# A change to a kernel

A Trainium2 kernel in raw Bass. Each change is traced through the code before it is run; then its result is given, and at the end why.

## The inputs

From the reference program:

~~~python
D_MODEL = 1024
BATCH = 1
SEQ = 1024
DEPTH = 2
RMS_EPS = 1e-5
CONV_WIDTH = 4
MLSTM_HEADS = 4
MLSTM_DH = D_MODEL // (2 * MLSTM_HEADS)
MLSTM_W = MLSTM_HEADS * MLSTM_DH
MLSTM_CHUNK = 64
DIFF_HEADS = 4
DIFF_DH = D_MODEL // (4 * DIFF_HEADS)
DIFF_DV = 2 * DIFF_DH
DIFF_QK_W = DIFF_HEADS * DIFF_DH
DIFF_W = DIFF_HEADS * DIFF_DV
Q_BLOCK = 128
AB_SPLITS = (2 * MLSTM_W, MLSTM_W, MLSTM_W, MLSTM_HEADS, MLSTM_HEADS,
             2 * DIFF_QK_W, 2 * DIFF_QK_W, DIFF_W)
AB_IN = sum(AB_SPLITS)
AB_OUT_IN = MLSTM_W + DIFF_W
SSM_INNER = 2 * D_MODEL
SSM_HEADDIM = 64
SSM_HEADS = SSM_INNER // SSM_HEADDIM
SSM_STATE = 128
SSM_GROUPS = 8
SSM_HPG = SSM_HEADS // SSM_GROUPS
SSM_CONV_CH = SSM_INNER + 2 * SSM_GROUPS * SSM_STATE
SSM_IN = SSM_INNER + SSM_CONV_CH + SSM_HEADS
SSM_CHUNK = 64
D_FF = 4 * D_MODEL
kernel_name = "hybrid_mlstm_diffattn_mamba2"
~~~

The reference program's inputs, by name, type and shape:

~~~text
x: float32 [1, 1024, 1024]
norm_mix_g: float32 [2, 1024]
norm_mlp_g: float32 [2, 1024]
ab_w_in: float32 [1, 1024, 3592]
ab_conv_w: float32 [1, 4, 1024]
ab_conv_b: float32 [1, 1024]
ab_i_bias: float32 [1, 4]
ab_f_bias: float32 [1, 4]
ab_mnorm_g: float32 [1, 512]
ab_lam_q1: float32 [1, 64]
ab_lam_k1: float32 [1, 64]
ab_lam_q2: float32 [1, 64]
ab_lam_k2: float32 [1, 64]
ab_dnorm_g: float32 [1, 512]
ab_w_out: float32 [1, 1024, 1024]
ssm_w_in: float32 [1, 1024, 6176]
ssm_conv_w: float32 [1, 4, 4096]
ssm_conv_b: float32 [1, 4096]
ssm_dt_bias: float32 [1, 32]
ssm_a_log: float32 [1, 32]
ssm_d: float32 [1, 32]
ssm_norm_g: float32 [1, 2048]
ssm_w_out: float32 [1, 2048, 1024]
mlp_w1: float32 [2, 1024, 4096]
mlp_w2: float32 [2, 4096, 1024]
final_g: float32 [1024]
~~~

## The kernel

This version passes the check below. Parts that the changes do not touch are left out, as marked.

~~~python
from contextlib import ExitStack, contextmanager
import numpy as np
import concourse.bass as bass
from concourse import mybir
F32 = mybir.dt.float32
F32R = mybir.dt.float32r
ALU = mybir.AluOpType
ACT = mybir.ActivationFunctionType
AX = mybir.AxisListType
P = 128
HALF = 512
D = 1024
T = 1024
KD = D // P
NC = T // P
EPS = 1e-5
FF = 4 * D
FB = 4 * P
N_FB = FF // FB
MH, DH = 4, 128
AH, AD = 4, 64
G, HPG, SP_, NS = 8, 4, 64, 128
SH = G * HPG
INNER = SH * SP_
GW = HPG * SP_
NEG = -1.0e30
LEAST = -3.4e38
TINY = 1.0e-30
SLOPE = 0.25
LAM_INIT = 0.8 - 0.6
class Silent:
    def _take(self, *a, **k):
        return self
# ... lines 34 to 38 left out
    def __init__(self, engine):
        self.e = engine
        self.base, self.rel, self.per, self.i = {}, {}, None, None
    def next(self, sem, by=1):
        key = sem.name
        self.rel[key] = self.rel.get(key, 0) + by
        value = self.base.get(key, 0) + self.rel[key]
        if self.i is not None:
            value = self.i * self.per[key] + value
        return value
    def skip(self, sem, by=1):
        self.rel[sem.name] = self.rel.get(sem.name, 0) + by
    def loop(self, n, body):
        engine, base = self.e, self.base
# ... lines 53 to 63 left out
def trunk(nc, x, norm_mix_g, norm_mlp_g, ab_w_in, ab_conv_w, ab_conv_b, ab_i_bias, ab_f_bias,
# ... lines 65 to 67 left out
    with ExitStack() as ctx:
        def sb(name, shape, dt=F32):
            return ctx.enter_context(nc.sbuf_tensor(name, shape, dt))
        def sem(name):
            return ctx.enter_context(nc.semaphore(name))
        X = sb("X", [P, KD, T])
        HH = sb("HH", [P, KD, T], F32R)
        HL = sb("HL", [P, KD, T], F32R)
# ... lines 76 to 80 left out
        R = sb("R", [P, T])
# ... lines 82 to 84 left out
        rstd = sb("rstd", [P, NC])
        conv_w = sb("conv_w", [P, 4, 2 * MH])
        conv_b = sb("conv_b", [P, 2 * MH])
        gate_bias = sb("gate_bias", [36, 1])
        mnorm = sb("mnorm", [P, MH])
# ... lines 90 to 102 left out
        ab_rows = nc.dram_tensor("ab_rows", [2, MH, T], F32).ap()
# ... lines 104 to 110 left out
        ssm_rows = nc.dram_tensor("ssm_rows", [2, SH, T], F32).ap()
        ssm_last = nc.dram_tensor("ssm_last", [SH, NC], F32).ap()
        ssm_at = phases.index("ssm") if "ssm" in phases else 0
        UNITS = 14
        with nc.sbuf_tensor("scratch", [P, UNITS * T], F32) as scratch:
            pass
        with nc.sbuf_tensor("below_z_lo", [P, (UNITS - 4) * T], F32), nc.sbuf_tensor("z_lo", [P, 4, T], F32R) as z_lo:
            pass
        def cut(k, n=1):
            return scratch[:, k * T:(k + n) * T]
        pair = [ctx.enter_context(nc.psum_tensor(f"pair{k}", [P, 2, HALF], F32)) for k in range(4)]
# ... lines 122 to 126 left out
        dve_done, act_done, pool_done = (sem(f"{n}_done") for n in ("dve", "act", "pool"))
# ... lines 128 to 157 left out
        conv_ready = sem("conv_ready")
        conv_summed = sem("conv_summed")
        decay_exp = sem("decay_exp")
        decay_ready = sem("decay_ready")
# ... lines 162 to 203 left out
        scores_ready = sem("scores_ready")
# ... lines 205 to 236 left out
        def load_unit(t, slot, dst, src):
            t.e.wait_ge(w_split[slot], t.next(w_split[slot]))
            t.e.sem_inc(begun, 1)
            t.e.dma_start(dst, src).then_inc(w_loaded[slot], 16)
        def split_unit(t, slot):
            t.e.wait_ge(w_loaded[slot], t.next(w_loaded[slot], 16))
            t.e.wait_ge(unit_done[slot], t.next(unit_done[slot]))
            t.e.sem_inc(begun, 1)
            t.e.tensor_copy(w_hi[:, slot, :], w_raw[:, slot, :]).then_inc(pool_done, 1)
            t.e.wait_ge(pool_done, t.next(pool_done))
            t.e.tensor_tensor(w_lo[:, slot, :], w_raw[:, slot, :], w_hi[:, slot, :].bitcast(F32),
                              ALU.subtract).then_inc(w_split[slot], 1)
        def products(t, ps, m, slot, col, rhs_hi, rhs_lo, first, last):
            for w, r in ((w_hi, rhs_hi), (w_hi, rhs_lo), (w_lo, rhs_hi)):
                for n in range(2):
                    ins = t.e.matmul(ps[0:m, n, :], w[:, slot, col:col + m], r[:, n * HALF:(n + 1) * HALF],
                                     start=first and w is w_hi and r is rhs_hi,
                                     stop=last and w is w_lo)
            return ins
        def project(t, slot, ks=range(KD), fresh=False):
            if 0 in ks:
                t.e.wait_ge(w_split[slot], t.next(w_split[slot]))
                t.e.wait_ge(pair_free[slot], t.next(pair_free[slot]))
            for k in ks:
                if fresh:
                    t.e.wait_ge(low_ready, t.next(low_ready))
                ins = products(t, pair[slot], P, slot, k * P, HH[:, k, :], HL[:, k, :], k == 0, k == KD - 1)
            if KD - 1 in ks:
                ins.then_inc(unit_done[slot], 1)
        def flat(ap):
            return ap.rearrange("p a n -> p (a n)")
        x_in = cut(0, 2).rearrange("p (b n) -> p b n", b=2)
        def sp_x(t):
            def body(i):
                for b in range(2):
                    t.e.wait_ge(x_read[b], t.next(x_read[b]))
                    t.e.dma_start(x_in[:, b, :], x[0, bass.ds(i * 2 * P + b * P, P), :]).then_inc(x_loaded[b], 16)
            t.loop(NC // 2, body)
        def pe_x(t):
            t.e.wait_ge(const_ready, t.next(const_ready))
            def body(i):
                for b in range(2):
                    t.e.wait_ge(x_loaded[b], t.next(x_loaded[b], 16))
                    t.e.wait_ge(pair_free[b], t.next(pair_free[b]))
                    for k in range(KD):
                        ins = t.e.transpose(pair[b][:, k // 4, k % 4 * P:(k % 4 + 1) * P],
                                            x_in[:, b, k * P:(k + 1) * P], ident[:, :])
                    ins.then_inc(turned_done[b], 1)
            t.loop(NC // 2, body)
        def act_x(t):
            def body(i):
                for b in range(2):
                    t.e.wait_ge(turned_done[b], t.next(turned_done[b]))
                    t.e.sem_inc(x_read[b], 1)
                    t.e.activation(X[:, :, bass.ds(i * 2 * P + b * P, P)],
                                   pair[b][:, :, :].rearrange("p a (c n) -> p (a c) n", n=P),
                                   ACT.Copy).then_inc(pair_free[b], 1)
            t.loop(NC // 2, body)
            t.e.drain().then_inc(resid_ready, 1)
        squares = cut(0, 2).rearrange("p (b n) -> p b n", b=2)
        square_sum = cut(2)
        def act_norm(t, which, power=-0.5):
            for k in range(KD):
                t.e.wait_ge(x_tile_ready, t.next(x_tile_ready))
                t.e.activation(HH[:, k, :], X[:, k, :], ACT.Copy,
                               scale=gains[:, which, k:k + 1]).then_inc(high_ready, 1)
                t.e.wait_ge(sq_used, t.next(sq_used))
                t.e.activation(squares[:, k % 2, :], X[:, k, :], ACT.Square).then_inc(sq_ready, 1)
            t.e.wait_ge(norm_sum, t.next(norm_sum))
            t.e.activation(R[:, :], flat(pair[3]), ACT.Ln, scale=1.0 / D, bias=eps_col[:, 0:1]).then_inc(act_done, 1)
            t.e.wait_ge(act_done, t.next(act_done))
            t.e.sem_inc(pair_free[3], 1)
            t.e.activation(R[:, :], R[:, :], ACT.Exp, scale=power).then_inc(r_ready, 1)
        def norm_tile(t, which, k):
# ... lines 311 to 315 left out
            if k == 0:
                t.e.tensor_copy(square_sum, squares[:, 0, :]).then_inc(dve_done, 1)
                t.e.wait_ge(dve_done, t.next(dve_done))
            else:
                t.e.tensor_tensor(square_sum, square_sum, squares[:, k % 2, :], ALU.add).then_inc(dve_done, 1)
                t.e.wait_ge(dve_done, t.next(dve_done))
# ... lines 322 to 324 left out
        def add_tile(t, k, p, norm):
            if norm is None:
                t.e.tensor_tensor(X[:, k, :], X[:, k, :], flat(pair[p]), ALU.add).then_inc(pair_free[p], 1)
            else:
                t.e.tensor_tensor(X[:, k, :], X[:, k, :], flat(pair[p]), ALU.add).then_inc(dve_done, 1)
                t.e.wait_ge(dve_done, t.next(dve_done))
                t.e.sem_inc(pair_free[p], 1)
                t.e.sem_inc(x_tile_ready, 1)
                if k > 0:
                    norm_tile(t, norm, k - 1)
                if k == KD - 1:
                    norm_tile(t, norm, k)
        def pe_first_unit(t):
            project(t, 0, fresh=True)
            t.e.wait_ge(sum_ready, t.next(sum_ready))
            t.e.wait_ge(pair_free[3], t.next(pair_free[3]))
            for n in range(2):
                ins = t.e.matmul(pair[3][:, n, :], ones[:, :], square_sum[:, n * HALF:(n + 1) * HALF],
                                 start=True, stop=True)
            ins.then_inc(norm_sum, 1)
        z = cut(3, 2).rearrange("p (b n) -> p b n", b=2)
        def sp_mlp(t, l):
            w1 = mlp_w1[l].rearrange("(k p) n -> p k n", p=P)
            w2 = mlp_w2[l].rearrange("(k p) n -> p k n", p=P)
            def body(i):
                for j in range(4):
                    load_unit(t, j % 2, w_raw[:, j % 2, :].rearrange("p (k n) -> p k n", k=KD),
                              w1[:, :, bass.ds(i * FB + j * P, P)])
                for j in range(4):
                    load_unit(t, j % 2, w_raw[:, j % 2, :].rearrange("p (k n) -> p k n", k=4),
                              w2[:, bass.ds(i * 4, 4), j * 2 * P:(j + 1) * 2 * P])
            t.loop(N_FB, body)
        def pool_units(t, n, slots):
            def body(i):
                for s in slots:
                    split_unit(t, s)
            t.loop(n, body)
        Z_LATE = [(m, k) for m in range(2) for k in range(3)] + [(0, 3), (1, 3)]
        Z_IN_TURN = [(m, k) for m in range(2) for k in range(4)]
        def mlp_pair(j, m):
            return j % 2 + 2 * (1 - m)
        def pe_mlp(t):
            def body(i, first):
                for j in range(1 if first else 0, 4):
                    project(t, j % 2)
                for j in range(4):
                    t.e.wait_ge(w_split[j % 2], t.next(w_split[j % 2]))
                    for m, k in Z_IN_TURN if j else Z_LATE:
                        p = mlp_pair(j, m)
                        if k == 0:
                            t.e.wait_ge(pair_free[p], t.next(pair_free[p]))
                        if j == 0 and m == 0:
                            t.e.wait_ge(z_low, t.next(z_low))
                        ins = products(t, pair[p], P, j % 2, k * 2 * P + m * P, z_hi[:, k, :],
                                       z_lo[:, k, :], k == 0, k == 3)
                        if k == 3:
                            ins.then_inc(unit_done[j % 2] if m else part_done[p], 1)
            body(0, True)
            t.loop(N_FB - 1, lambda i: body(i, False))
        def dve_mlp(t, norm):
            t.e.wait_ge(r_ready, t.next(r_ready))
            def body(i, norm):
# ... lines 387 to 396 left out
                for j in range(4):
                    for m in range(2):
                        p = mlp_pair(j, m)
                        if m:
                            t.e.wait_ge(unit_done[j % 2], t.next(unit_done[j % 2]))
                        else:
                            t.e.wait_ge(part_done[p], t.next(part_done[p]))
                        add_tile(t, 2 * j + m, p, norm)
            t.loop(N_FB - 1, lambda i: body(i, None))
            body(N_FB - 1, norm)
        def act_mlp(t):
            def body(i):
                for j in range(4):
                    t.e.wait_ge(z_ready, t.next(z_ready))
                    t.e.activation(z[:, j % 2, :], z[:, j % 2, :], ACT.Square).then_inc(act_done, 1)
                    t.e.wait_ge(act_done, t.next(act_done))
                    t.e.activation(z_hi[:, j, :], z[:, j % 2, :], ACT.Copy).then_inc(z_high, 1)
            t.loop(N_FB, body)
        C_MQ, C_MK, C_MV, C_MO = 0, MH * DH, 2 * MH * DH, 3 * MH * DH
        C_MI, C_MF = 4 * MH * DH, 4 * MH * DH + MH
        C_DQ = C_MF + MH
        C_DK, C_DV = C_DQ + 2 * AH * AD, C_DQ + 4 * AH * AD
        AB_UNITS = (C_DQ, C_DK, C_DV, C_MQ, C_MK, C_MV, C_MO)
# ... lines 420 to 425 left out
        o_t = cut(6)
        conv_y, conv_th = cut(7), cut(8)
        mq, mk = cut(9), cut(10)
        v_tok = cut(4).rearrange("p (c e) -> p c e", c=NC)
        kw_tok = cut(12).rearrange("p (c e) -> p c e", c=NC)
        c_all = conv_th.rearrange("p (c e) -> p c e", c=NC)
        h_tok = conv_y.rearrange("p (c e) -> p c e", c=NC)
        o_gate = mk
        hm_t = mq
        gate_raw = cut(13)[:, 0:KD * 36].rearrange("p (k n) -> p k n", k=KD)
        lam_rows = cut(12)[:, 0:4 * AD].rearrange("p (a n) -> p a n", a=4)
        def pair_chunks(p):
            return pair[p][:, :, :].rearrange("p a (c n) -> p (a c) n", n=P)
        def chunks(ap):
            return ap.rearrange("p (c n) -> p c n", c=NC)
        def turned(p, c):
            return pair[p][:, c // 4, c % 4 * P:(c % 4 + 1) * P]
        def act_ab_small(t):
            w = ab_w_in[0].rearrange("(k p) n -> p k n", p=P)
            col = dict(allow_slow_non_contiguous=True)
            t.e.wait_ge(ab_zeroed, t.next(ab_zeroed))
            for dst, src in (
                    (gate_raw[:, :, 0:MH], w[:, :, C_MI:C_MI + MH]),
                    (gate_raw[:, :, 32:32 + MH], w[:, :, C_MF:C_MF + MH]),
                    (conv_w[:, :, :], ab_conv_w[0].rearrange("j (m p) -> p j m", p=P)),
                    (conv_b[:, :], ab_conv_b[0].rearrange("(m p) -> p m", p=P)),
                    (gate_bias[0:MH, :], ab_i_bias[0].rearrange("(p a) -> p a", a=1)),
                    (gate_bias[32:32 + MH, :], ab_f_bias[0].rearrange("(p a) -> p a", a=1)),
# ... lines 454 to 458 left out
                    (lam_rows[:, 3, :], ab_lam_k2.to_broadcast([P, AD]))):
                t.e.dma_start(dst, src, **(col if len(dst.shape) == 3 or dst.shape[1] <= 8 else {})
                              ).then_inc(ab_small, 16)
        AB_SMALL = 12 * 16
# ... lines 463 to 465 left out
        def pe_gates(t):
            t.e.wait_ge(gate_split, t.next(gate_split))
            t.e.wait_ge(pair_free[2], t.next(pair_free[2]))
            M = 32 + MH
            for k in range(KD):
                for w, r in ((gate_hi, HH), (gate_hi, HL), (gate_lo, HH)):
                    for n in range(2):
                        ins = t.e.matmul(pair[2][0:M, n, :], w[:, k, :], r[:, k, n * HALF:(n + 1) * HALF],
                                         start=(k == 0 and w is gate_hi and r is HH),
                                         stop=(k == KD - 1 and w is gate_lo))
            ins.then_inc(gates_done, 1)
        def pe_gate_cols(t):
            t.e.wait_ge(rows_turn, t.next(rows_turn))
            t.e.wait_ge(pair_free[1], t.next(pair_free[1]))
            for q, row in enumerate((row_g, row_w, row_m)):
                for c in range(NC):
                    at = (q * NC + c) * MH
                    ins = t.e.transpose(pair[1][:, 0, at:at + MH], row[0:MH, c * P:(c + 1) * P], ident[0:MH, 0:MH])
            ins.then_inc(rows_turned, 1)
        def dve_gates(t):
# ... lines 486 to 488 left out
            t.e.tensor_tensor(gate_lo[:, :, :], gate_raw[:, :, :], gate_hi[:, :, :].bitcast(F32),
                              ALU.subtract).then_inc(gate_split, 1)
            t.e.tensor_scalar(conv_w[:, :, :], conv_w[:, :, :], 0.5, None, ALU.mult).then_inc(dve_done, 1)
            t.e.wait_ge(dve_done, t.next(dve_done))
            t.e.tensor_scalar(conv_b[:, :], conv_b[:, :], 0.5, None, ALU.mult).then_inc(dve_done, 1)
            t.e.wait_ge(dve_done, t.next(dve_done))
            t.e.tensor_scalar(mnorm[:, :], mnorm[:, :], 0.5, None, ALU.mult).then_inc(dve_done, 1)
# ... lines 496 to 598 left out
        def width(qb):
            return (qb + 1) * P
        def halves(qb):
            return (width(qb) + HALF - 1) // HALF
        def pe_scores(t, qb, m):
            t.e.wait_ge(pair_free[2], t.next(pair_free[2]))
            part = slice(m * AD, (m + 1) * AD)
            for n in range(halves(qb)):
                w = min(HALF, width(qb) - n * HALF)
                ins = t.e.matmul(pair[2][:, n, 0:w], qd[part, qb * P:(qb + 1) * P],
                                 kd[part, n * HALF:n * HALF + w], start=True, stop=True)
            ins.then_inc(scores_ready, 1)
        def pe_turn_probs(t, qb, n):
            if n == 0:
                t.e.wait_ge(probs_ready, t.next(probs_ready))
                t.e.wait_ge(pair_free[3], t.next(pair_free[3]))
            else:
                t.e.wait_ge(probs_t_ready, t.next(probs_t_ready))
            for kb in range(4 * n, min(4 * n + 4, qb + 1)):
                ins = t.e.transpose(pair[3][:, 0, kb % 4 * P:(kb % 4 + 1) * P],
                                    prob[qb % 2][1][:, kb * P:(kb + 1) * P], ident[:, :])
            ins.then_inc(probs_turned, 1)
        def pe_values(t, qb):
            t.e.wait_ge(probs_t_ready, t.next(probs_t_ready))
            for kb in range(qb + 1):
                ins = t.e.matmul(pair[3][:, 1, 0:P], vd[:, kb, :], prob_t[:, kb * P:(kb + 1) * P],
                                 start=(kb == 0), stop=(kb == qb))
            ins.then_inc(values_ready, 1)
        def dve_scores(t, qb, m):
            w, b = width(qb), qb % 2
            t.e.wait_ge(scores_ready, t.next(scores_ready))
            if m == 1 and qb >= 2:
                for _ in range(halves(qb - 2)):
                    t.e.wait_ge(probs_turned, t.next(probs_turned))
            t.e.sem_inc(begun, 1)
            t.e.tensor_tensor_reduce(prob[b][m][:, 0:w], flat(pair[2])[:, 0:w], bias_dist[:, T - w:T], 1.0,
                                     LEAST, ALU.add, ALU.max, stat[:, b, m:m + 1]).then_inc(dve_done, 1)
            t.e.wait_ge(dve_done, t.next(dve_done))
            t.e.sem_inc(pair_free[2], 1)
            t.e.tensor_scalar(stat[:, b, m:m + 1], stat[:, b, m:m + 1], -1.0, None, ALU.mult).then_inc(max_ready, 1)
        def dve_probs(t, qb):
            w, b = width(qb), qb % 2
            for m in range(2):
                t.e.wait_ge(exp_ready, t.next(exp_ready))
            t.e.reciprocal(stat[:, b, 4:6], stat[:, b, 2:4]).then_inc(dve_done, 1)
            t.e.wait_ge(dve_done, t.next(dve_done))
            t.e.tensor_tensor(stat[:, b, 5:6], stat[:, b, 5:6], lam[:, 2:3], ALU.mult).then_inc(dve_done, 1)
            t.e.tensor_scalar(prob[b][0][:, 0:w], prob[b][0][:, 0:w], stat[:, b, 4:5], None, ALU.mult).then_inc(dve_done, 1)
            t.e.wait_ge(dve_done, t.next(dve_done, 2))
            t.e.scalar_tensor_tensor(out=prob[b][1][:, 0:w], in0=prob[b][1][:, 0:w], scalar=stat[:, b, 5:6],
                                     in1=prob[b][0][:, 0:w], op0=ALU.mult, op1=ALU.add).then_inc(probs_ready, 1)
        def act_probs(t, qb, m):
            w, b = width(qb), qb % 2
            t.e.wait_ge(max_ready, t.next(max_ready))
            t.e.activation(prob[b][m][:, 0:w], prob[b][m][:, 0:w], ACT.Exp, bias=stat[:, b, m:m + 1],
                           accum_out=stat[:, b, 2 + m:3 + m]).then_inc(exp_ready, 1)
        def act_turned(t, qb, n):
            w = min(HALF, width(qb) - n * HALF)
            t.e.wait_ge(probs_turned, t.next(probs_turned))
            t.e.activation(prob_t[:, n * HALF:n * HALF + w], pair[3][:, 0, 0:w], ACT.Copy).then_inc(probs_t_ready, 1)
        def act_values(t, qb):
            t.e.wait_ge(values_ready, t.next(values_ready))
            t.e.activation(o_t[:, qb * P:(qb + 1) * P], pair[3][:, 1, 0:P], ACT.Copy).then_inc(act_done, 1)
            t.e.wait_ge(act_done, t.next(act_done))
            t.e.sem_inc(pair_free[3], 1)
        def turn(t, p, src):
            t.e.wait_ge(pair_free[p], t.next(pair_free[p]))
            for c in range(NC):
                ins = t.e.transpose(turned(p, c), src(c), ident[:, :])
            return ins
        def scaled(t, out, s, by=1.0):
            t.e.wait_ge(unit_done[s], t.next(unit_done[s]))
            t.e.scalar_tensor_tensor(out=out, in0=flat(pair[s]), scalar=by, in1=R[:, :], op0=ALU.mult,
                                     op1=ALU.mult).then_inc(dve_done, 1)
            t.e.wait_ge(dve_done, t.next(dve_done))
            t.e.sem_inc(pair_free[s], 1)
        def nothing():
            pass
        def dve_conv_sum(t, y, s, w, m, beside=nothing):
            scaled(t, conv_in[:, 3:3 + T], s)
            t.e.sem_inc(conv_begun, 1)
            beside()
            for tap in range(3):
                if tap == 0:
                    t.e.wait_ge(conv_ready, t.next(conv_ready))
                else:
                    t.e.wait_ge(dve_done, t.next(dve_done))
                ins = t.e.scalar_tensor_tensor(out=y, in0=conv_in[:, tap:tap + T], scalar=w[:, tap, m],
                                               in1=y, op0=ALU.mult, op1=ALU.add)
                ins.then_inc(conv_summed if tap == 2 else dve_done, 1)
        def dve_conv_silu(t, out, y, th):
            t.e.wait_ge(tanh_ready, t.next(tanh_ready))
            t.e.scalar_tensor_tensor(out=out, in0=th, scalar=1.0, in1=y, op0=ALU.add, op1=ALU.mult).then_inc(dve_done, 1)
            t.e.wait_ge(dve_done, t.next(dve_done))
        def dve_conv(t, out, y, th, s, w, m, beside=nothing, late=nothing):
            dve_conv_sum(t, y, s, w, m, beside)
            late()
            dve_conv_silu(t, out, y, th)
        def act_conv_tap(t, y, w, b, m):
            t.e.wait_ge(conv_begun, t.next(conv_begun))
            t.e.activation(y, conv_in[:, 3:3 + T], ACT.Identity, scale=w[:, 3, m], bias=b[:, m]).then_inc(conv_ready, 1)
        def act_conv_tanh(t, y, th):
            t.e.wait_ge(conv_summed, t.next(conv_summed))
            t.e.activation(th, y, ACT.Tanh).then_inc(tanh_ready, 1)
        def act_conv(t, y, th, w, b, m):
            act_conv_tap(t, y, w, b, m)
            act_conv_tanh(t, y, th)
        def sp_projections(t, i, units):
            w = ab_w_in[0].rearrange("(k p) n -> p k n", p=P)
            for j, c in enumerate(units):
                load_unit(t, j % 2, w_raw[:, j % 2, :].rearrange("p (k n) -> p k n", k=KD),
                          w[:, :, bass.ds(i * P + c, P)])
        def pe_attend(t, beside):
            for qb in range(NC + 1):
                if qb < NC:
                    pe_scores(t, qb, 0)
                if qb >= 1:
                    pe_turn_probs(t, qb - 1, 0)
                if qb < NC:
                    if beside:
                        project(t, qb // 2 % 2, range(4 * (qb % 2), 4 * (qb % 2) + 2))
                    pe_scores(t, qb, 1)
                if qb >= 1 and halves(qb - 1) > 1:
                    pe_turn_probs(t, qb - 1, 1)
                if qb < NC and beside:
                    project(t, qb // 2 % 2, range(4 * (qb % 2) + 2, 4 * (qb % 2) + 4))
                if qb >= 1:
                    pe_values(t, qb - 1)
            t.e.wait_ge(o_squared, t.next(o_squared))
            t.e.wait_ge(pair_free[2], t.next(pair_free[2]))
            for n in range(2):
                ins = t.e.matmul(pair[2][:, n, :], ones[:, :], prob[0][0][:, n * HALF:(n + 1) * HALF],
                                 start=True, stop=True)
            ins.then_inc(o_sum, 1)
        def dve_unit(t, j, i):
            if j < 2:
                dve_conv(t, (mq, mk)[j], conv_y, conv_th, j % 2, conv_w, bass.ds(i + j * MH, 1))
                t.e.sem_inc(mqk_ready, 1)
            elif j == 2:
                scaled(t, conv_y, 0)
                t.e.sem_inc(mv_ready, 1)
            else:
                scaled(t, conv_in[:, 3:3 + T], 1)
                t.e.sem_inc(mo_ready, 1)
        def act_unit(t, j, i):
            if j < 2:
                act_conv(t, conv_y, conv_th, conv_w, conv_b, bass.ds(i + j * MH, 1))
        def dve_attend(t, i, beside):
            for qb in range(NC):
                dve_scores(t, qb, 0)
                if beside and qb == 6:
                    dve_unit(t, 2, i + 1)
                dve_scores(t, qb, 1)
                dve_probs(t, qb)
                if beside and qb in (2, 4):
                    dve_conv_sum(t, conv_y, qb // 2 - 1, conv_w, bass.ds(i + 1 + (qb // 2 - 1) * MH, 1))
                if beside and qb in (3, 5):
                    dve_conv_silu(t, (mq, mk)[qb // 2 - 1], conv_y, conv_th)
                    t.e.sem_inc(mqk_ready, 1)
            if beside:
                dve_unit(t, 3, i + 1)
            for _ in range(2 * halves(NC - 1)):
                t.e.wait_ge(probs_turned, t.next(probs_turned))
            t.e.tensor_scalar(bias_dist, bias_dist, SLOPE, None, ALU.mult).then_inc(dve_done, 1)
            t.e.wait_ge(dve_done, t.next(dve_done))
            t.e.sem_inc(gates_free, 1)
            t.e.wait_ge(o_rstd, t.next(o_rstd))
            t.e.tensor_tensor(o_t, o_t, prob[0][1], ALU.mult).then_inc(o_normed, 1)
            t.e.wait_ge(y_high, t.next(y_high))
            t.e.scalar_tensor_tensor(out=y_lo[:, 1, :], in0=o_t, scalar=dnorm[:, bass.ds(i, 1)],
                                     in1=y_hi[:, 1, :].bitcast(F32), op0=ALU.mult,
                                     op1=ALU.subtract).then_inc(y_ready, 1)
        def act_attend(t, i, beside):
            for qb in range(NC + 1):
                if beside and qb in (3, 5):
                    act_conv_tanh(t, conv_y, conv_th)
                if qb < NC:
                    act_probs(t, qb, 0)
                if qb >= 1:
                    act_turned(t, qb - 1, 0)
                if qb < NC:
                    act_probs(t, qb, 1)
                if qb >= 1 and halves(qb - 1) > 1:
                    act_turned(t, qb - 1, 1)
                if qb >= 1:
                    act_values(t, qb - 1)
                if beside and qb in (2, 4):
                    act_conv_tap(t, conv_y, conv_w, conv_b, bass.ds(i + 1 + (qb // 2 - 1) * MH, 1))
            t.e.activation(prob[0][0], o_t, ACT.Square).then_inc(o_squared, 1)
            t.e.wait_ge(o_sum, t.next(o_sum))
            t.e.activation(prob[0][1], flat(pair[2]), ACT.Ln, scale=1.0 / DH, bias=eps_col[:, 0:1]).then_inc(act_done, 1)
            t.e.wait_ge(act_done, t.next(act_done))
            t.e.sem_inc(pair_free[2], 1)
            t.e.activation(prob[0][1], prob[0][1], ACT.Exp, scale=-0.5).then_inc(o_rstd, 1)
            t.e.wait_ge(o_normed, t.next(o_normed))
            t.e.activation(y_hi[:, 1, :], o_t, ACT.Copy, scale=dnorm[:, bass.ds(i, 1)]).then_inc(y_high, 1)
        def sp_gate_rows(t, i):
            t.e.wait_ge(gates_free, t.next(gates_free))
            t.e.sem_inc(begun, 1)
            t.e.dma_start(gate_w, ab_rows[0, bass.ds(i, 1), :].to_broadcast([P, T])).then_inc(gates_here, 16)
            t.e.dma_start(inter, ab_rows[1, bass.ds(i, 1), :].to_broadcast([P, T])).then_inc(gates_here, 16)
        def sp_out(t, i):
            wo = ab_w_out[0].rearrange("(a r) n -> r a n", a=2)
            for j in range(2):
                load_unit(t, j, w_raw[:, j, :].rearrange("p (a n) -> p a n", a=2),
                          wo[bass.ds(i * P, P), :, j * HALF:(j + 1) * HALF])
        def pe_out(t, j):
            t.e.wait_ge(w_split[j], t.next(w_split[j]))
            for m in range(4):
                p = 2 + m % 2
                t.e.wait_ge(pair_free[p], t.next(pair_free[p]))
                for k in range(2):
                    ins = products(t, pair[p], P, j, k * HALF + m * P, y_hi[:, k, :], y_lo[:, k, :], k == 0, k == 1)
                ins.then_inc(unit_done[j] if m == 3 else part_done[p], 1)
        def dve_out(t, j, ms=range(4), norm=None):
            for m in ms:
                p = 2 + m % 2
                if m == 3:
                    t.e.wait_ge(unit_done[j], t.next(unit_done[j]))
                else:
                    t.e.wait_ge(part_done[p], t.next(part_done[p]))
                add_tile(t, 4 * j + m, p, norm)
        def pe_mlstm(t, out):
            t.e.wait_ge(mqk_ready, t.next(mqk_ready, 2))
            turn(t, 3, lambda c: mk[:, c * P:(c + 1) * P]).then_inc(k_turned, 1)
            t.e.wait_ge(mv_ready, t.next(mv_ready))
            turn(t, 2, lambda c: conv_y[:, c * P:(c + 1) * P]).then_inc(v_turned, 1)
            if out:
                project(t, 0)
            t.e.wait_ge(pair_free[3], t.next(pair_free[3]))
            for c in range(NC):
                ins = t.e.matmul(turned(3, c), mk[:, c * P:(c + 1) * P], mq[:, c * P:(c + 1) * P],
                                 start=True, stop=True)
            ins.then_inc(qk_done, 1)
            t.e.wait_ge(kw_ready, t.next(kw_ready))
            t.e.wait_ge(v_tok_ready, t.next(v_tok_ready))
            t.e.wait_ge(pair_free[2], t.next(pair_free[2]))
            for c in range(NC - 1):
                t.e.matmul(turned(2, c), kw_tok[:, c, :], v_tok[:, c, :], start=True, stop=True)
                ins = t.e.matmul(pair[2][:, 1, 3 * P + c:3 * P + c + 1], kw_tok[:, c, :], ones[:, 0:1],
                                 start=True, stop=True)
            ins.then_inc(state_parts, 1)
            project(t, 1)
            if out:
                t.e.wait_ge(y_ready, t.next(y_ready, 2))
                pe_out(t, 0)
            t.e.wait_ge(weights_ready, t.next(weights_ready))
            t.e.wait_ge(states_ready, t.next(states_ready))
            t.e.wait_ge(pair_free[3], t.next(pair_free[3]))
            t.e.wait_ge(pair_free[2], t.next(pair_free[2]))
            for c in range(NC):
                w = gate_w[:, c * P:(c + 1) * P]
                q = mq[:, c * P:(c + 1) * P]
                t.e.matmul(turned(3, c), w, v_tok[:, c, :], start=True, stop=(c == 0))
                if c > 0:
# ... lines 854 to 865 left out
        def dve_mlstm(t, i, out):
# ... lines 867 to 886 left out
            t.e.sem_inc(weights_ready, 1)
            t.e.scalar_tensor_tensor(out=mq, in0=mq, scalar=DH ** -0.5, in1=inter, op0=ALU.mult,
                                     op1=ALU.mult).then_inc(dve_done, 1)
            t.e.wait_ge(dve_done, t.next(dve_done))
# ... lines 891 to 970 left out
        U_MLSTM = (C_MQ, C_MK, C_MV, C_MO)
# ... lines 972 to 981 left out
            def body(i):
                sp_projections(t, i + 1, U_MLSTM)
                w = ab_w_in[0].rearrange("(k p) n -> p k n", p=P)
                for j, c in enumerate((C_DQ, C_DK)):
                    load_unit(t, j, w_raw[:, j, :].rearrange("p (k n) -> p k n", k=KD), w[:, :, bass.ds((i + 1) * P + c, P)])
                    if j == 0:
                        sp_gate_rows(t, i + 1)
                sp_out(t, i)
                load_unit(t, 0, w_raw[:, 0, :].rearrange("p (k n) -> p k n", k=KD), w[:, :, bass.ds((i + 1) * P + C_DV, P)])
            t.loop(MH - 1, body)
            sp_out(t, MH - 1)
        def pool_ab_units(t):
            for s in (0, 1, 0, 1, 0):
                split_unit(t, s)
            pool_units(t, MH - 1, (0, 1, 0, 1, 0, 1, 0, 1, 0))
            for s in (0, 1):
                split_unit(t, s)
# ... lines 999 to 1003 left out
            def body(i):
                t.e.wait_ge(qk_ready, t.next(qk_ready))
                pe_attend(t, True)
                pe_mlstm(t, True)
# ... lines 1008 to 1013 left out
        def dve_ab(t, norm):
            t.e.wait_ge(dist_ready, t.next(dist_ready))
            dve_mlstm(t, 0, False)
            def body(i):
                dve_attend(t, i, True)
                dve_mlstm(t, i + 1, True)
            t.loop(MH - 1, body)
            dve_attend(t, MH - 1, False)
            dve_out(t, 0, norm=norm)
            dve_out(t, 1, norm=norm)
        def act_ab(t):
            act_mlstm(t, 0)
            def body(i):
                act_attend(t, i, True)
                act_mlstm(t, i + 1)
            t.loop(MH - 1, body)
            act_attend(t, MH - 1, False)
        C_Z, C_X, C_B, C_C = 0, INNER, 2 * INNER, 2 * INNER + G * NS
        C_DT = C_C + G * NS
        M_B, M_C = INNER // P, INNER // P + G
# ... lines 1034 to 1048 left out
        def sp_ssm_small(t):
            w = ssm_w_in[0].rearrange("(k p) n -> p k n", p=P)
            col = dict(allow_slow_non_contiguous=True)
            t.skip(resid_ready, max(ssm_at - 1, 0))
            t.e.wait_ge(resid_ready, t.next(resid_ready))
            for dst, src in (
# ... lines 1055 to 1061 left out
                    (snorm[:, :], ssm_norm_g[0].rearrange("(m p) -> p m", p=P))):
                t.e.dma_start(dst, src, **col).then_inc(ssm_small, 16)
        SSM_SMALL = 8 * 16
        def pe_steps(t):
            t.e.wait_ge(gate_split, t.next(gate_split))
            t.e.wait_ge(pair_free[2], t.next(pair_free[2]))
            for k in range(KD):
                for w, r in ((gate_hi, HH), (gate_hi, HL), (gate_lo, HH)):
                    for n in range(2):
                        ins = t.e.matmul(pair[2][0:SH, n, :], w[:, k, 0:SH], r[:, k, n * HALF:(n + 1) * HALF],
                                         start=(k == 0 and w is gate_hi and r is HH),
                                         stop=(k == KD - 1 and w is gate_lo))
            ins.then_inc(gates_done, 1)
        def pe_step_cols(t):
            t.e.wait_ge(rows_turn, t.next(rows_turn))
            t.e.wait_ge(pair_free[3], t.next(pair_free[3]))
            for q, row in enumerate((dt_row, a_row, wa_row)):
                for c in range(NC):
                    at = q * NC * SH + c * SH
                    ins = t.e.transpose(pair[3][:, at // HALF, at % HALF:at % HALF + SH], row[0:SH, c * P:(c + 1) * P],
                                        ident[0:SH, 0:SH])
            ins.then_inc(rows_turned, 1)
# ... lines 1084 to 1163 left out
        def sp_ssm(t):
            w = ssm_w_in[0].rearrange("(k p) n -> p k n", p=P)
            wo = ssm_w_out[0].rearrange("(q a p) n -> q p a n", a=2, p=P)
            def unit(s, at):
                load_unit(t, s, w_raw[:, s, :].rearrange("p (k n) -> p k n", k=KD), w[:, :, at])
            def out_unit(i, j):
                load_unit(t, j, w_raw[:, j, :].rearrange("p (a n) -> p a n", a=2),
                          wo[bass.ds(i, 1), :, :, j * HALF:(j + 1) * HALF].rearrange("q p a n -> (q p) a n"))
            def row(i, r):
                t.e.wait_ge(mix_free[r % 2], t.next(mix_free[r % 2]))
                t.e.sem_inc(begun, 1)
                t.e.dma_start(mix[r % 2], ssm_rows[0, bass.ds(i * HPG + r, 1), :].to_broadcast([P, T])
                              ).then_inc(mix_here[r % 2], 16)
            def exps(i, m):
                t.e.wait_ge(exp_free[m], t.next(exp_free[m]))
                t.e.sem_inc(begun, 1)
                for b in range(2):
                    t.e.dma_start(exp_a[m][b * SP_:(b + 1) * SP_, :],
                                  ssm_rows[1, bass.ds(i * HPG + 2 * m + b, 1), :].to_broadcast([SP_, T])
                                  ).then_inc(exp_here[m], 16)
            def group(i, out, more):
                if out:
                    unit(0, bass.ds(i * GW + C_X, P))
                    unit(1, bass.ds(i * GW + C_X + P, P))
                row(i, 0)
                row(i, 1)
                if out:
                    out_unit(i - 1, 0)
                unit(1, bass.ds(i * GW + C_Z, P))
                unit(0, bass.ds(i * GW + C_Z + P, P))
                if out:
                    out_unit(i - 1, 1)
# ... lines 1196 to 1198 left out
                if more:
                    unit(0, bass.ds((i + 1) * NS + C_C, P))
                exps(i, 1)
                if more:
                    unit(1, bass.ds((i + 1) * NS + C_B, P))
            unit(0, bass.ds(C_C, P))
            unit(1, bass.ds(C_B, P))
            unit(0, bass.ds(C_X, P))
            unit(1, bass.ds(C_X + P, P))
            t.e.wait_ge(srows_made, t.next(srows_made, 2))
            t.e.dma_start(ssm_rows[0], a_row[0:SH, :]).then_inc(srows_kept, 16)
# ... lines 1210 to 1219 left out
        def pool_ssm_units(t):
            for s in (0, 1, 0, 1, 1, 0, 0, 1):
                split_unit(t, s)
            pool_units(t, G - 2, (0, 1) * 4)
            for s in (0, 1) * 4:
                split_unit(t, s)
        OUT_PAIRS = ((0, 2, 1, 3), (1, 0, 2, 3))
        def pe_ssm_out(t, j):
            t.e.wait_ge(w_split[j], t.next(w_split[j]))
            for m, p in enumerate(OUT_PAIRS[j]):
                t.e.wait_ge(pair_free[p], t.next(pair_free[p]))
                for k in range(2):
                    ins = products(t, pair[p], P, j, k * HALF + m * P, y_hi[:, k, :], y_lo[:, k, :], k == 0, k == 1)
                ins.then_inc(unit_done[j] if m == 3 else part_done[p], 1)
        def dve_ssm_out(t, j, lo, hi, norm=None):
            for m in range(lo, hi):
                p = OUT_PAIRS[j][m]
                if m == 3:
                    t.e.wait_ge(unit_done[j], t.next(unit_done[j]))
                else:
                    t.e.wait_ge(part_done[p], t.next(part_done[p]))
                add_tile(t, 4 * j + m, p, norm)
# ... lines 1242 to 1308 left out
        def dve_ssm(t, norm):
            def conv(out, s, m, beside=nothing, late=nothing):
                dve_conv(t, out, ssm_y, ssm_th, s, sconv_w, m, beside, late)
            def group(i, out, more):
                def by_head(q, lo, n):
                    return step_cols[:, q, :, bass.ds(i * HPG + lo, n)].rearrange("p c (r a) -> p c r a", a=1)
                def out_tiles(j, lo, hi):
                    dve_ssm_out(t, j, lo, hi)
                def weights(r):
                    t.e.wait_ge(decay_exp, t.next(decay_exp))
                    t.e.tensor_tensor(mix[r % 2], mix[r % 2], cb, ALU.mult).then_inc(mix_ready, 1)
                def times_dt(m):
                    t.e.wait_ge(x_turned, t.next(x_turned))
                    t.e.tensor_tensor(x_dt[:, :, m * P:(m + 1) * P].rearrange("p c (r e) -> p c r e", r=2),
                                      pair_chunks(2).rearrange("p c (r e) -> p c r e", r=2),
                                      by_head(0, 2 * m, 2).to_broadcast([P, NC, 2, SP_]), ALU.mult).then_inc(dve_done, 1)
                    t.e.wait_ge(dve_done, t.next(dve_done))
                    t.e.sem_inc(pair_free[2], 1)
                def gate(m):
                    t.e.wait_ge(z_tanh, t.next(z_tanh))
                    t.e.scalar_tensor_tensor(out=z_t[m], in0=conv_in[:, 3:3 + T], scalar=1.0, in1=z_t[m],
                                             op0=ALU.add, op1=ALU.mult).then_inc(dve_done, 1)
                    t.e.wait_ge(dve_done, t.next(dve_done))
# ... lines 1332 to 1346 left out
                def gated(m):
                    t.e.scalar_tensor_tensor(out=y_t[m], in0=z_t[m], scalar=0.5, in1=y_t[m], op0=ALU.mult,
                                             op1=ALU.mult).then_inc(dve_done, 1)
                    t.e.wait_ge(dve_done, t.next(dve_done))
                    t.e.sem_inc(y_gated, 1)
# ... lines 1352 to 1358 left out
                times_dt(0)
                conv(x_t[1], 1, bass.ds(i * 2 + 1, 1), (lambda: out_tiles(0, 0, 1)) if out else nothing,
                     (lambda: out_tiles(0, 1, 3)) if out else nothing)
                t.e.sem_inc(x_ready, 1)
                if out:
# ... lines 1364 to 1416 left out
                def low(m):
                    t.e.wait_ge(y_high, t.next(y_high))
                    t.e.scalar_tensor_tensor(out=y_lo[:, m, :], in0=y_t[m], scalar=snorm[:, bass.ds(i * 2 + m, 1)],
                                             in1=y_hi[:, m, :].bitcast(F32), op0=ALU.mult,
                                             op1=ALU.subtract).then_inc(y_ready, 1)
                if more:
                    conv(b_t, 1, bass.ds(i + 1 + M_B, 1), lambda: low(0), lambda: low(1))
                    t.e.sem_inc(bc_ready, 1)
                else:
                    low(0)
                    low(1)
# ... lines 1428 to 1433 left out
            def conv(m):
                act_conv(t, ssm_y, ssm_th, sconv_w, sconv_b, m)
            def decays(i, r):
                m = r % 2
                t.e.wait_ge(mix_here[m], t.next(mix_here[m], 16))
                for c in range(NC):
                    part = slice(c * P, (c + 1) * P)
                    t.e.activation(mix[m][:, part], mix[m][:, part], ACT.Relu, scale=-1.0,
                                   bias=step_cols[:, 1, c, bass.ds(i * HPG + r, 1)]).then_inc(act_done, 1)
                t.e.wait_ge(act_done, t.next(act_done, NC))
                t.e.activation(mix[m], mix[m], ACT.Exp, scale=-1.0).then_inc(decay_exp, 1)
# ... lines 1445 to 1481 left out
        def pe_final(t):
            t.e.wait_ge(resid_ready, t.next(resid_ready))
            for c in range(NC):
                b = c % 4
                t.e.wait_ge(pair_free[b], t.next(pair_free[b]))
                for k in range(KD):
                    ins = t.e.transpose(pair[b][:, k // 4, k % 4 * P:(k % 4 + 1) * P],
                                        X[:, k, c * P:(c + 1) * P], ident[:, :])
                ins.then_inc(turned_done[c % 2], 1)
        def act_final(t):
            for c in range(NC):
                b = c % 4
                t.e.wait_ge(turned_done[c % 2], t.next(turned_done[c % 2]))
                t.e.activation(sq_out[:, c % 2, :], pair[b][:, :, :].rearrange("p a n -> p (a n)"), ACT.Square,
                               accum_out=ss[:, c:c + 1]).then_inc(act_done, 1)
                t.e.wait_ge(act_done, t.next(act_done))
                t.e.activation(rstd[:, c:c + 1], ss[:, c:c + 1], ACT.Ln, scale=1.0 / D,
                               bias=eps_col[:, 0:1]).then_inc(act_done, 1)
                t.e.wait_ge(act_done, t.next(act_done))
                t.e.activation(rstd[:, c:c + 1], rstd[:, c:c + 1], ACT.Exp, scale=-0.5).then_inc(rstd_ready, 1)
# ... lines 1502 to 1514 left out
        def sp_final(t):
            t.e.wait_ge(resid_ready, t.next(resid_ready))
            t.e.dma_start(final_row, final_g.rearrange("(a n) -> a n", a=1).to_broadcast([P, D])).then_inc(row_gain, 16)
            for c in range(NC):
                t.e.wait_ge(rows_ready, t.next(rows_ready))
                t.e.dma_start(out[0, c * P:(c + 1) * P, :], y_out[:, c % 4, :]).then_inc(stored[c % 4], 16)
            for b in range(4):
                t.e.wait_ge(stored[b], t.next(stored[b], NC // 4 * 16))
# ... lines 1523 to 1525 left out
        def _(sp):
            t = Tally(sp)
            sp_x(t)
            for ph in phases:
# ... lines 1530 to 1534 left out
                if ph[:3] == "mlp":
                    sp_mlp(t, int(ph[3]))
            t.skip(resid_ready, n_phases - 1 - (max(ssm_at - 1, 0) + 1 if "ssm" in phases else 0))
            sp_final(t)
        @block.gpsimd
# ... lines 1540 to 1614 left out
        def _(dve):
# ... lines 1616 to 1625 left out
            for n, ph in enumerate(phases):
                norm = which[phases[n + 1]] if n + 1 < n_phases else None
                if ph == "ab":
                    dve_gates(t)
# ... lines 1630 to 1638 left out
_INS = ["x", "norm_mix_g", "norm_mlp_g", "ab_w_in", "ab_conv_w", "ab_conv_b", "ab_i_bias", "ab_f_bias",
# ... lines 1640 to 1642 left out
def kernel(**inputs):
# ... lines 1644 to 1649 left out
    for name in _INS:
        a = _np.ascontiguousarray(inputs[name])
        arrays[f"in_{name}_dram"] = a
        args.append(nc.dram_tensor(f"in_{name}_dram", a.shape, _mybir.dt.from_np(a.dtype), kind="ExternalInput").ap())
    args.append(nc.dram_tensor("out_0_dram", (1, T, D), _mybir.dt.float32, kind="ExternalOutput").ap())
# ... lines 1655 to 1658 left out
~~~

## The check

Each version is built for the chip and then run in the instruction-level simulator with its race detector on. The run must end, and the outputs must be finite and agree with the reference within bounds. A version can fail by a data race, a semaphore race, a deadlock, NaN or inf, wrong values, a read of memory that it has not written, or a refusal by the build. The simulator fills memory that was never written with NaN and refuses most reads of bytes that still belong to an earlier tile. The race detector takes semaphore waits and drains, with what follows from them, as order. Queue order serves between TensorE's matmuls and transposes, except in the row-tile case below; on another engine it does not order a compute instruction's write after an earlier compute instruction's read, whatever the distance. It also counts as data races, when nothing orders them, two engines on one PSUM bank and 32-partition quadrant, reads included; two matmuls from different row tiles of one tiling mode into one bank and quadrant; and two Pool instructions in which different Q7 cores both read or both write the same 16 partitions, the cores being counted from each operand's start partition. A wait on an engine's compute instruction covers its earlier compute instructions. Most reads of SBUF or PSUM bytes last written under another tensor's name are refused, padding included.

## Change 1, to the kernel above

~~~diff
--- before.py
+++ after.py
@@ -674,24 +674,28 @@
             t.e.sem_inc(pair_free[s], 1)
         def nothing():
             pass
-        def dve_conv_sum(t, y, s, w, m, beside=nothing):
+        def dve_conv_begin(t, s):
             scaled(t, conv_in[:, 3:3 + T], s)
             t.e.sem_inc(conv_begun, 1)
-            beside()
-            for tap in range(3):
+        def dve_conv_taps(t, y, w, m, taps):
+            for tap in taps:
                 if tap == 0:
                     t.e.wait_ge(conv_ready, t.next(conv_ready))
-                else:
-                    t.e.wait_ge(dve_done, t.next(dve_done))
                 ins = t.e.scalar_tensor_tensor(out=y, in0=conv_in[:, tap:tap + T], scalar=w[:, tap, m],
                                                in1=y, op0=ALU.mult, op1=ALU.add)
-                ins.then_inc(conv_summed if tap == 2 else dve_done, 1)
+                if tap == 2:
+                    ins.then_inc(conv_summed, 1)
+                else:
+                    ins.then_inc(dve_done, 1)
+                    t.e.wait_ge(dve_done, t.next(dve_done))
         def dve_conv_silu(t, out, y, th):
             t.e.wait_ge(tanh_ready, t.next(tanh_ready))
             t.e.scalar_tensor_tensor(out=out, in0=th, scalar=1.0, in1=y, op0=ALU.add, op1=ALU.mult).then_inc(dve_done, 1)
             t.e.wait_ge(dve_done, t.next(dve_done))
         def dve_conv(t, out, y, th, s, w, m, beside=nothing, late=nothing):
-            dve_conv_sum(t, y, s, w, m, beside)
+            dve_conv_begin(t, s)
+            beside()
+            dve_conv_taps(t, y, w, m, range(3))
             late()
             dve_conv_silu(t, out, y, th)
         def act_conv_tap(t, y, w, b, m):
@@ -745,15 +749,21 @@
                 act_conv(t, conv_y, conv_th, conv_w, conv_b, bass.ds(i + j * MH, 1))
         def dve_attend(t, i, beside):
             for qb in range(NC):
+                unit = qb // 2 - 1
+                col = bass.ds(i + 1 + unit * MH, 1)
                 dve_scores(t, qb, 0)
+                if beside and qb in (2, 4):
+                    dve_conv_begin(t, unit)
+                if beside and qb in (3, 5):
+                    dve_conv_taps(t, conv_y, conv_w, col, (2,))
                 if beside and qb == 6:
                     dve_unit(t, 2, i + 1)
                 dve_scores(t, qb, 1)
                 dve_probs(t, qb)
                 if beside and qb in (2, 4):
-                    dve_conv_sum(t, conv_y, qb // 2 - 1, conv_w, bass.ds(i + 1 + (qb // 2 - 1) * MH, 1))
+                    dve_conv_taps(t, conv_y, conv_w, col, (0, 1))
                 if beside and qb in (3, 5):
-                    dve_conv_silu(t, (mq, mk)[qb // 2 - 1], conv_y, conv_th)
+                    dve_conv_silu(t, (mq, mk)[unit], conv_y, conv_th)
                     t.e.sem_inc(mqk_ready, 1)
             if beside:
                 dve_unit(t, 3, i + 1)
@@ -770,20 +780,20 @@
                                      op1=ALU.subtract).then_inc(y_ready, 1)
         def act_attend(t, i, beside):
             for qb in range(NC + 1):
-                if beside and qb in (3, 5):
-                    act_conv_tanh(t, conv_y, conv_th)
                 if qb < NC:
                     act_probs(t, qb, 0)
                 if qb >= 1:
                     act_turned(t, qb - 1, 0)
+                if beside and qb in (2, 4):
+                    act_conv_tap(t, conv_y, conv_w, conv_b, bass.ds(i + 1 + (qb // 2 - 1) * MH, 1))
+                if beside and qb in (3, 5):
+                    act_conv_tanh(t, conv_y, conv_th)
                 if qb < NC:
                     act_probs(t, qb, 1)
                 if qb >= 1 and halves(qb - 1) > 1:
                     act_turned(t, qb - 1, 1)
                 if qb >= 1:
                     act_values(t, qb - 1)
-                if beside and qb in (2, 4):
-                    act_conv_tap(t, conv_y, conv_w, conv_b, bass.ds(i + 1 + (qb // 2 - 1) * MH, 1))
             t.e.activation(prob[0][0], o_t, ACT.Square).then_inc(o_squared, 1)
             t.e.wait_ge(o_sum, t.next(o_sum))
             t.e.activation(prob[0][1], flat(pair[2]), ACT.Ln, scale=1.0 / DH, bias=eps_col[:, 0:1]).then_inc(act_done, 1)
~~~

### Trace

1. Hunks in order.
 - `dve_conv_sum` is split into `dve_conv_begin` (`scaled` into `conv_in`, then `conv_begun`) and `dve_conv_taps` (taps over a list; `conv_ready`, `dve_done`, `conv_summed`). The wait on `dve_done` moves from before a tap to after taps 0 and 1.
 - `dve_conv` calls begin, `beside`, all taps, `late`, silu.
 - `dve_attend` gains `unit` and `col`. Begin moves to qb 2 and 4, between the two `dve_scores` calls. Taps 0 and 1 stay at the end of those blocks, and tap 2 goes to qb 3 and 5 between the scores.
 - `act_attend` moves `act_conv_tap` and `act_conv_tanh` between `act_turned(qb-1, 0)` and `act_probs(qb, 1)`.
 - Touched: `conv_in`, `conv_y`, `conv_th`, pairs 0 and 1. No new allocation.

2. Tally counts. Old taps: tap 0 inc, wait, tap 1 inc, wait, tap 2 inc `conv_summed`. New `range(3)`: tap 0 waits `conv_ready`, incs `dve_done`, waits; tap 1 incs, waits; tap 2 incs `conv_summed`. The same 2 increments and 2 waits of `dve_done` occur. Split as (0, 1) and (2,), the total per loop trip is also unchanged, and `t.next` sits directly after each increment, so no value belongs to another instruction. Interleaving with `dve_scores` keeps this: its one `dve_done` is waited before `max_ready` is attached to the next instruction.

3. `dve_conv`, used by `dve_unit` and the printed ssm group: does a callback now sit between dependent taps? No. `beside()` precedes tap 0 as before, and `late()` follows tap 2. The printed callers of `dve_conv_sum` were `dve_conv` and `dve_attend`, both rewritten. Callers in left-out lines cannot be judged.

4. Does unit 0's projection exist at DVE qb 2? PE does `project(t, qb // 2 % 2, ...)`: qb 0 slot 0 k 0..3, qb 1 slot 0 k 4..7 with `unit_done[0]`, qb 2 and 3 slot 1, qb 4 and 5 slot 0, qb 6 and 7 slot 1. DVE begin(0) runs after `scores_ready` of (2,0), which PE issues after the qb 1 projection. At qb 4, begin(1) needs `unit_done[1]`, raised at PE qb 3, before `pe_scores(4, 0)`. Neither wait needs later PE work.

5. Deadlock at qb 2. DVE: scores(2,0), begin(0), scores(2,1), probs(2), taps 0 and 1. ACT: probs(2,0), turned(1,0), conv_tap, probs(2,1), values(1). PE: scores(2,0), turn_probs(1,0), project, scores(2,1), project, values(1). ACT's conv_tap waits `conv_begun`, which DVE gives before scores(2,1); begin needs only the earlier PE unit. turned(1,0) needs `probs_ready` of qb 1, already given by DVE, and `pair_free[3]` from act_values(0). DVE probs(2) needs exp(2,1), which comes after the completed conv_tap. PE scores(2,1) needs `pair_free[2]` from DVE scores(2,0). No edge points back.

6. Deadlock at qb 3. ACT: probs(3,0), turned(2,0), tanh, probs(3,1). tanh waits `conv_summed`, given by DVE after scores(3,0) and before scores(3,1). scores(3,0) needs PE scores(3,0), which needs `pair_free[2]` from DVE scores(2,1). turned(2,0) needs `probs_ready` of qb 2, issued before DVE took up qb 3. DVE silu comes after probs(3) and waits `tanh_ready`, earlier on ACT than exp(3,1). Closed.

7. Deadlock at qb 4 and 5, where halves(4) = 2. PE qb 5: scores(5,0), turn(4,0), project, scores(5,1), turn(4,1), which waits `probs_t_ready` from act_turned(4,0). ACT does turned(4,0) before tanh, so this copy is not held by the tap. scores(5,1) on DVE waits `probs_turned` for qb 3, one half, already done. act_turned(4,1) follows probs(5,1), needing only DVE scores(5,1). Units 2 and 3 at qb 6 and after the loop keep their places. The last call, `beside` false, adds nothing on either engine. No cycle.

8. Data on `conv_in`. Begin(0) now writes it one half-block earlier. Could ACT still be reading the previous output-gate value? The left-out mLSTM lines hold that read, but DVE has passed `exp_ready` waits of attend qb 0 and 1, which come later on ACT than any mLSTM instruction; a wait covers the engine's earlier ones. Begin(1) at qb 4 overwrites what tap 2 of unit 0 read at qb 3. Queue order is no order for a DVE write after a read, but scores(3,1) waits on a `dve_done` attached after tap 2, and that covers it. ACT's tap-3 read was covered by `conv_ready`.

9. Data on `conv_y`. Is tap 2 ordered after tap 1, across qb 2 to 3? `t.e.wait_ge(dve_done, t.next(dve_done))` after tap 1 closes it; the Trainium skill warns in the VectorE page that DRAIN alone does not make a same-engine read after write safe, so this wait matters. tanh follows `conv_summed`; silu follows `tanh_ready`. ACT conv_tap of unit 1 at qb 4 overwrites `conv_y` read by silu(0): silu is waited by `dve_done`, then `conv_begun` is given, which ACT waits on. At the first unit, old `h_tok` readers on PE precede the attend scores, whose `scores_ready` DVE waited before `conv_begun`.

10. `conv_th`: tanh(1) at qb 5 overwrites what silu(0) read, ordered by silu's wait and the later `conv_summed`. Old PE readers of `c_all` lie before the scores too. `mq` and `mk` are written at the same points as before.

11. PSUM. Begin(0) reads both banks of pair 0 while PE may write pair 1, pair 2 or pair 3: other banks. PE returns to pair 0 at qb 4 through `pair_free[0]`, given after the waited `scaled`. For pair 1 the next write is at qb 6, through `pair_free[1]`. ACT's moved instructions read only SBUF.

12. Indices. `col` is built on every qb. For qb 0 and 1, `unit` is -1 and the start is i + 1 - 4, i.e. -3..-1 in the loop; would that be used? No: only `dve_conv_taps` at qb 2..5 consumes it, with unit 0 (i + 1, 1..3) or unit 1 (i + 5, 5..7), inside the 8 columns of `conv_w`. ACT uses the same columns through its own expression. Whether merely forming the negative one draws a builder objection is unknown and gives no printed fault.

13. Operands are unchanged in kind; values are computed in the same order from the same data: tap 3 plus bias, then taps 0, 1, 2. Nothing found fails. The riskiest new access is begin(1) overwriting `conv_in` after the detached tap 2, closed by the `dve_done` wait inside `dve_scores(t, 3, 1)`. The remaining doubts are the unused negative slice and unseen callers. The forecast is that the version passes.

Verdict before the run: it passes the check (chance of passing: 90 in 100).

### Result

The version passed the check.

## Why change 1 passed

A near version failed with a data race:

~~~text
PsumBankConflict: PSUM bank conflict (core 0): PE WRITE(pair2) and the earlier DVE READ(pair2) both use PSUM bank 4, partitions 0-31, and nothing orders them: the earlier instruction is DVE instruction #126 and engine PE is only synchronized with DVE instructions through #125.
[cut]
~~~

From that version to this one:

~~~diff
--- before.py
+++ after.py
@@ -682,9 +682,11 @@
                 if tap == 0:
                     t.e.wait_ge(conv_ready, t.next(conv_ready))
-                else:
-                    t.e.wait_ge(dve_done, t.next(dve_done))
                 ins = t.e.scalar_tensor_tensor(out=y, in0=conv_in[:, tap:tap + T], scalar=w[:, tap, m],
                                                in1=y, op0=ALU.mult, op1=ALU.add)
-                ins.then_inc(conv_summed if tap == 2 else dve_done, 1)
+                if tap == 2:
+                    ins.then_inc(conv_summed, 1)
+                else:
+                    ins.then_inc(dve_done, 1)
+                    t.e.wait_ge(dve_done, t.next(dve_done))
         def dve_conv_silu(t, out, y, th):
             t.e.wait_ge(tanh_ready, t.next(tanh_ready))
~~~

The easiest place to break was the gap between `dve_conv_taps(..., (0, 1))` at qb 2 or 4 and `(2,)` at qb 3 or 5. `dve_scores` runs in that gap and shares `dve_done`. Here tap 1 is followed at once by `t.e.wait_ge(dve_done, t.next(dve_done))`, so the Tally owes nothing when `dve_scores` begins. Its own `t.next(dve_done)` then names the value that only its `tensor_tensor_reduce` supplies, and `t.e.sem_inc(pair_free[2], 1)` follows a finished read of `pair[2]`.

In the near version the wait stood before taps 1 and 2. After `(0, 1)` one increment was unclaimed, so the wait in the next `dve_scores` asked for the value that tap 1 had already promised. `pair_free[2]` could rise while the reduce still read the bank. The message fits: PE is synchronized through DVE #125 (likely tap 1), while the read is #126 (likely the reduce). It does not name the code lines. The wait before tap 2 restored the count only afterwards.

The deciding rule comes from the code's Tally: a wait takes the next unclaimed value, not the value of the instruction above it. The bank conflict comes from the message, and the PSUM page agrees. In the kernel before the change all three taps ran inside one `dve_conv_sum`, so each debt was paid before any `dve_scores`.

On a chip. No chip run of this version is shown, and a pass in the simulator leaves that open.

The trace in hindsight. The forecast was right. Step 2 decided it: the counts match, and `t.next` directly follows each increment, so `dve_scores` waits for its own reduce. Step 9 tied the moved wait to tap 2 reading tap 1's `conv_y`; that holds, but the near run shows its other duty, already covered by step 2, of keeping `pair_free[2]` honest. Steps 8, 9 and 10 rested partly on left-out mLSTM lines for the old readers of `conv_in`, `h_tok` and `c_all`; the pass settles them for this checker. It also settles the doubts of steps 12 and 13: the unused negative `bass.ds` start is accepted by the builder, and no unseen caller broke.

To carry over. When a chain of instructions that share one counting semaphore is split so that other code that waits on the same semaphore runs between the parts, check that the waits of each part claim all its increments. Otherwise the next wait on that semaphore in the inserted code claims an older increment and can release its buffer early.
